# A change to a kernel

A Trainium2 kernel in raw Bass. Each change is traced through the code before it is run; then its result is given, and at the end why.

## The inputs

From the reference program:

~~~python
D_MODEL = 1024
BATCH = 1
SEQ = 256
DEPTH = 1
MIX_WIDTH = D_MODEL
CONV_CH = MIX_WIDTH // 2
RWKV_CH = MIX_WIDTH - CONV_CH
RWKV_HEAD = 64
RWKV_HEADS = RWKV_CH // RWKV_HEAD
CONV_WIDTH = 31
LORA_W = 64
LORA_A = 64
LORA_G = 128
RWKV_PROJ = 3 * RWKV_CH + LORA_W + LORA_A + LORA_G
IN_PROJ = 2 * CONV_CH + RWKV_PROJ
RWKV_SPLITS = [RWKV_CH, 2 * RWKV_CH, 3 * RWKV_CH, 3 * RWKV_CH + LORA_W, 3 * RWKV_CH + LORA_W + LORA_A]
PEER_HEADS = 8
PEER_NKEYS = 128
PEER_EXPERTS = PEER_NKEYS * PEER_NKEYS
PEER_DQ = 256
PEER_TOPK = 16
PEER_CHUNK = 128
RMS_EPS = 1e-6
LN_EPS = 1e-5
GN_EPS = 64e-5
F32 = jnp.float32
HEAD_DIM = 128
DSA_HEADS = 4
MOBA_HEADS = 4
IDX_HEADS = 8
IDX_DIM = 64
DSA_TOPK_MAX = 256
MOBA_BLOCK = 256
MOBA_TOPK = 3
D_FF = -(-8 * D_MODEL // 768) * 256
ROPE_THETA = 10000.0
EPS = 1e-6
NEG = -1e30
DSA_Q_BLOCK = 128
MOBA_Q_BLOCK = 32
DSA_W = DSA_HEADS * HEAD_DIM
MOBA_W = MOBA_HEADS * HEAD_DIM
IN_W = sum(IN_SIZES)
N_MOD = 6
def setup_inputs(seed=0):
    out = dict(first_inputs(seed))
    for name, value in second_inputs(seed + 1).items():
        if name != "x":
            out[name + "_2"] = value
    return out
def setup_inputs(seed=0):
    import zlib
    import numpy as np
    out = dict(_drawn_inputs(seed))
    spreads = {}
    factors = {'norm_mix_g': 4.509,
     'conv_dw_b': 5.268,
     'conv_ln_w': 6.759,
     'conv_ln_b': 6.914,
     'rwkv_w2': 2.905,
     'rwkv_a0': 4.147,
     'rwkv_k_k': 3.416,
     'rwkv_k_a': 3.591,
     'rwkv_gn_w': 7.424,
     'rwkv_gn_b': 7.369,
     'norm_ffn_g': 8.0,
     'g_mix_norm_2': 5.077,
     'g_ffn_norm_2': 4.07,
     'g_q_dsa_2': 8.0,
     'g_k_dsa_2': 8.0,
     'g_q_moba_2': 8.0,
     'g_k_moba_2': 8.0}
    for name, (base, spread) in spreads.items():
        noise = np.random.default_rng([zlib.crc32(name.encode()), seed]).standard_normal(out[name].shape)
        drawn = base * np.exp(spread * noise) if base else spread * noise
        out[name] = __import__('jax').numpy.asarray(drawn.astype(out[name].dtype))
    for name, factor in factors.items():
        out[name] = (out[name] * factor).astype(out[name].dtype)
    return out
~~~

## The kernel

This version passes the check below. Parts that the changes do not touch are left out, as marked.

~~~python
from contextlib import ExitStack
import numpy as np
import concourse.bass as bass
from concourse import mybir
ALU = mybir.AluOpType
ACT = mybir.ActivationFunctionType
F32 = mybir.dt.float32
U32 = mybir.dt.uint32
F32R = mybir.dt.float32r
AX_X = mybir.AxisListType.X
P = 128
D = 1024
KT = D // P
T = 256
TT = T // P
# ... lines 16 to 21 left out
HEADS, NKEYS, TOPK = 8, 128, 16
# ... lines 23 to 30 left out
RING = 4
# ... lines 32 to 49 left out
NCONST = _n
# ... lines 51 to 57 stand in the diff
NSLOTS = _n
KEYS_AT, ROPE_AT, EARLY_ROWS = NSLOTS, NSLOTS + 1, NSLOTS + 2
DECAY = float(np.exp(np.float64(-0.5)))
ORDER_IN = (12, 13, 4, 5, 6, 7, 0, 1, 2, 3, 8, 9, 10, 11)
def shape_constants():
    c = np.zeros((P, NCONST), np.float32)
# ... lines 64 to 98 left out
def build(nc, xT_in, vecs_in, consts_in, slots_in, experts_in, out):
    with ExitStack() as ctx:
        def sb(name, shape, dt=F32):
            return ctx.enter_context(nc.sbuf_tensor(name, shape, dt))
        def sem(name):
            return ctx.enter_context(nc.semaphore(name))
        psum = [ctx.enter_context(nc.psum_tensor(f"bank{i}", [P, 512], F32)) for i in range(8)]
# ... lines 106 to 108 left out
        uT = sb("uT", [P, KT, T])
        mixT = sb("mixT", [P, KT, T])
# ... lines 111 to 113 left out
        mod2 = sb("mod2", [P, 48])
        gain = sb("gain", [P, 4, KT])
# ... lines 116 to 138 left out
        def vcol(name, j=0, n=1):
            return vec[:, VCOL[name] + j:VCOL[name] + j + n]
        ident, ones, bones = cst("ident"), cst("ones"), cst("bones")
        slot_loaded = [sem(f"slot_loaded{i}") for i in range(RING)]
        slot_used = [sem(f"slot_used{i}") for i in range(RING)]
        def slot(n, width=512, kts=KT, rounded=False):
            return (ring_r if rounded else ring)[:, n % RING, 0:kts * width].rearrange("p (k n) -> p k n", k=kts)
        def wait_slot(eng, n):
            eng.wait_ge(slot_loaded[n % RING], 16 * (n // RING + 1))
        def free_slot(ins, n):
            ins.then_inc(slot_used[n % RING], 1)
        def load_slots(eng, first, last):
            for n in range(first, min(last, NSLOTS)):
                if n >= RING:
                    eng.wait_ge(slot_used[n % RING], n // RING)
                w = 2 * CH if n == SLOTS["lora"][0] else SLOT
                eng.dma_start(ring[:, n % RING, 0:w], slots_in[n][:, 0:w]).then_inc(slot_loaded[n % RING], 16)
        def after(name, part=None):
            o, w = SLOTS[name]
            return o + (w if part is None else part) + RING
# ... lines 159 to 167 left out
        seq_v, seq_a, seq_g = sem("seq_v"), sem("seq_a"), sem("seq_g")
        chains = {}
        def chain(key, eng, s):
# ... lines 171 to 173 left out
            return chains[key]
        GV = [(0, [SLOTS["ada"][0] + j for j in range(4)]), (0, [SLOTS["ada_b"][0] + j for j in range(4)]),
              (0, [SLOTS["ada_b"][0] + 4 + j for j in range(4)]), (1, None),
              (1, [SLOTS["mod2b"][0] + j for j in range(4)]), (1, [SLOTS["mod2c"][0] + j for j in range(4)])]
        MOD_BANK = (6, 6, 7, 7, 3, 3)
        gv_out, gv_col = sem("gv_out"), sem("gv_col")
        early_loaded, early_used = [sem(f"early_loaded{j}") for j in range(4)], sem("early_used")
# ... lines 181 to 187 stand in the diff
                if slots is None:
# ... lines 189 to 204 left out
        def act_mod(act, g):
            slots = GV[g][1]
            if slots is None:
                act.wait_ge(early_used, 4)
            else:
                act.wait_ge(slot_used[slots[3] % RING], slots[3] // RING + 1)
            if g:
                act.wait_ge(gv_col, g)
            act.copy(mrow_early if slots is None else mrow, psum[MOD_BANK[g]][:, :]).then_inc(gv_out, 1)
        def pe_mod_cols(pe, g):
            pe.wait_ge(gv_out, g + 1)
            row = mrow_early if GV[g][1] is None else mrow
            for m in range(4):
                ins = pe.matmul(psum[MOD_BANK[g]][:, 0:16].rearrange("p (j m) -> p m j", m=4)[:, m, :],
                                row[:, m * P:(m + 1) * P], ident[:, 0:P:32], start=True, stop=True)
            ins.then_inc(gv_col, 1)
        def dve_mod(dve, g):
            dve.wait_ge(gv_col, g + 1)
            cols, bias = slice(16 * (g % 3), 16 * (g % 3) + 16), ("ada_b", "b_mod_2")[g // 3]
            return dve.tensor_tensor((mod1, mod2)[g // 3][:, cols], psum[MOD_BANK[g]][:, 0:16], vcol(bias, 16 * (g % 3), 16),
                                     ALU.add)
# ... lines 226 to 292 left out
        PLAIN = 2
        def plain_pieces(pe, n, mm):
            wait_slot(pe, n)
            for k in range(KT):
                pe.wait_ge(nm_shift, shifted[0] + k + 1)
                for i in range(PLAIN):
                    ins = pe.matmul(psum[i][:, 0:T], slot(n)[:, k, i * P:(i + 1) * P], uT[:, k, :],
                                    start=(k == 0), stop=(k == KT - 1))
                    if k == KT - 1:
                        ins.then_inc(mm, 1)
# ... lines 303 to 350 left out
        split_hi, split_lo, split_xhi, split_xlo = (sem("split_" + x) for x in ("hi", "lo", "xhi", "xlo"))
# ... lines 352 to 395 left out
            def act_hi(self, act, i):
                if i < len(self.pieces):
                    wait_slot(act, self.pieces[i][0])
                    if i >= self.buffers:
                        act.wait_ge(self.mm, self.pieces[i - self.buffers][3] + 1)
                    act.copy(self.part(i), self.weights(i)).then_inc(self.hi_made, 1)
            def dve_lo(self, dve, i):
                if i < len(self.pieces):
                    dve.wait_ge(self.hi_made, self.base + i + 1)
                    dve.tensor_tensor(self.weights(i, True), self.weights(i), self.part(i),
                                      ALU.subtract).then_inc(self.lo_made, 1)
# ... lines 407 to 638 left out
                v(dve.tensor_scalar(fgsq[:, 0:4], vcol("final_g", 0, 4), 1.0 / D, None, ALU.mult))
                v(dve.tensor_tensor(fgsq[:, 0:4], fgsq[:, 0:4], vcol("final_g", 0, 4), ALU.mult))
                v(dve.tensor_scalar(fgsq[:, 4:8], vcol("final_g", 4, 4), D ** -0.5, None, ALU.mult))
# ... lines 642 to 662 left out
        mean, var, squares = area(7182, T), area(7438, T), uT[:, 0:CT, :]
# ... lines 664 to 676 left out
        SBANKS = 5
# ... lines 678 to 702 left out
        def tiles4(bank, n=C):
            return bank[:, 0:CT * n].rearrange("p (c x) -> p c x", c=CT)
        with nc.Block() as block:
# ... lines 706 to 953 left out
            def _(act):
# ... lines 955 to 998 left out
                for ct in range(CT):
# ... lines 1000 to 1005 stand in the diff
                         **how)
        def residual_block(tag, name, tiles, rhs, gates, load, at, width=512, kts=KT, buffers=6, x_split=None,
                           squares=True, early_rows=False, split=None, following=None):
            ev = sem(tag + "_ev")
# ... lines 1010 to 1012 left out
            with nc.Block() as block:
                @block.sync
                def _(sp):
# ... lines 1016 to 1021 stand in the diff
                    for i in range(len(tiles)):
                        sp3.pe_products(pe, i, psum[i][:, 0:T], wait_x=squares).then_inc(mm, 1)
# ... lines 1024 to 1071 left out
        NHP = 2 * HEADS
# ... lines 1073 to 1083 left out
        ptok = area(0, TT, D)
# ... lines 1085 to 1091 stand in the diff
            return temps[:, at:at + n].rearrange(f"p ({' '.join(names)}) -> p {' '.join(names)}",
# ... lines 1093 to 1097 left out
        best, posu = temp(1728, TT, TOPK), temp(1760, TT, TOPK).bitcast(U32)
# ... lines 1099 to 1106 stand in the diff
        rows_used, dotted, gelued, diag_ready = (sem(x) for x in ("rows_used", "dotted", "gelued", "diag_ready"))
        px_ev, px_mm, px_out, px_sq, px_gsq, px_ms, px_var = (sem("px_" + x) for x in ("ev", "mm", "out", "sq", "gsq",
# ... lines 1109 to 1115 stand in the diff
        def row_of(h, tt, k):
# ... lines 1117 to 1119 left out
        def half_tile(tt):
# ... lines 1121 to 1132 stand in the diff
                load_slots(sp, SLOTS["w_in2"][0], after("w_q"))
# ... lines 1134 to 1146 left out
                                                    ).then_inc(row_loaded[r % GRING], 16)
# ... lines 1148 to 1157 stand in the diff
                        pe.wait_ge(sc_used, h - 1)
                    for tt in range(TT):
                        for p in range(2):
                            ins = pe.matmul(psum[6 + h % 2][:, (2 * tt + p) * NKEYS:(2 * tt + p + 1) * NKEYS],
# ... lines 1162 to 1174 stand in the diff
                              start=(k == 0), stop=(k == KT - 1))
                def out_gsum(tt, k):
                    if k < GSQ_DVE:
                        pe.wait_ge(px_gsq, GSQ_DVE * tt + k + 1)
                    else:
                        pe.wait_ge(px_gsqa, (KT - GSQ_DVE) * tt + k - GSQ_DVE + 1)
                    ins = pe.matmul(psum[1][:, half_tile(tt)], ones, gsq[:, k, half_tile(tt)],
                                    start=(k == 0), stop=(k == KT - 1))
                    if k == KT - 1:
                        ins.then_inc(px_ms, 1)
                pe_mod(pe, 3, 0, 2)
                wait_slot(pe, SLOTS["w_q"][0])
                for k in range(KT):
                    pe.wait_ge(nm_shift, shifted[0] + k + 1)
                    for i in range(PLAIN):
                        ins = pe.matmul(psum[4 + i][:, 0:T], slot(SLOTS["w_q"][0])[:, k, i * P:(i + 1) * P], uT[:, k, :],
# ... lines 1191 to 1208 stand in the diff
                        for k in range(TOPK):
                            r, n = row_of(h, tt, k), tt * TOPK + k
                            if h < HEADS - 2:
                                if n == 4:
                                    piece(2 * h + 4)
                                if n == 12:
# ... lines 1215 to 1231 stand in the diff
                for k in range(KT):
                    out_gsum(1, k)
                pe.sem_inc(nm_ms, 1)
            @block.scalar
            def _(act):
                def best_exp(h):
                    act.wait_ge(tk_best, h + 1)
                    act.activation(picked(prob, h), picked(prob, h), ACT.Exp).then_inc(tk_exp, 1)
# ... lines 1240 to 1251 stand in the diff
                for k in range(KT):
                    act.wait_ge(nm_n, KT * NORMED + k + 1)
                    act.activation(uT[:, k, :], uT[:, k, :], ACT.Identity, bias=mod1[:, 24 + k:25 + k]).then_inc(nm_shift, 1)
                for k in range(0, KT, 2):
# ... lines 1256 to 1274 stand in the diff
                            r, n = row_of(h, tt, k), tt * TOPK + k
                            if h < HEADS - 2:
                                if n == 7:
                                    q_out(2 * h + 4)
                                    wq.act_hi(act, 2 * h + 6 - PLAIN)
# ... lines 1280 to 1293 stand in the diff
                act.wait_ge(rows_used, NROW)
                act.copy(ptok[:, 1, 0:512], psum[2][:, :]).then_inc(px_ev, 1)
                squares(1)
                act.sem_inc(nm_sq, KT)
                for tt in range(TT):
                    act.wait_ge(px_var, 2 * tt + 2)
                    act.activation(roots[:, :, half_tile(tt)], roots[:, :, half_tile(tt)], ACT.Ln).then_inc(px_ln, 1)
# ... lines 1301 to 1304 left out
            def _(dve):
# ... lines 1306 to 1331 left out
                            dve.sem_inc(slot_used[(SLOTS["w_q"][0] + h // 2) % RING], 1)
# ... lines 1333 to 1345 left out
                def cand_step(s, ts=both):
                    t0 = ts.start
                    top_step(s, lambda j: cand[:, t0 + j, :], lambda j: cwork[:, t0 + j, :], lambda j: best[:, t0 + j, :],
                             lambda j: posu[:, t0 + j, :], ts.stop - t0)
# ... lines 1350 to 1372 left out
                def make_diag(h, tt, k):
                    r, at = row_of(h, tt, k), h * TOPK + k
                    dve.wait_ge(gelued, r + 1)
                    if r >= DIAGS:
# ... lines 1377 to 1394 stand in the diff
                                      ALU.add).then_inc(px_var, 1)
                    dve.wait_ge(px_var, 2 * tt + 1)
                    dve.scalar_tensor_tensor(roots[:, 1, half_tile(tt)], roots[:, 0, half_tile(tt)], RMS_EPS,
                                             psum[1][:, half_tile(tt)], ALU.mult, ALU.add).then_inc(px_var, 1)
                dve.wait_ge(nm_rstd, 2 * NORMED + 2)
                for k in range(KT):
# ... lines 1401 to 1409 stand in the diff
                        key_step(0, s, ts)
# ... lines 1411 to 1416 left out
                    for half in range(2):
                        decode(half, 0, ts)
# ... lines 1419 to 1432 stand in the diff
                        for k in range(TOPK):
                            r, n = row_of(h, tt, k), tt * TOPK + k
                            dve.wait_ge(row_loaded[r % GRING], 16 * (r // GRING + 1))
                            dve.tensor_tensor_reduce(rows[:, r % GRING, 0:D], rows[:, r % GRING, 0:D], utok[:, tt, :],
                                                     1.0, 0.0, ALU.mult, ALU.add, hdot[:, r:r + 1]).then_inc(dotted, 1)
# ... lines 1438 to 1473 stand in the diff
        mix2_norm = Norm(gain[:, 2, :], mod2[:, 0:8], roots[:, 1, :])
# ... lines 1475 to 1478 left out
        wi = area(11520, TT, HEADS)
        IDX_SCALE = (8 ** -0.5) * (64 ** -0.5)
        full = slice(0, P)
        def item(kind, s, col, dst, func=ACT.Copy, scale=1.0):
            return kind, s, col, dst, func, scale
        items = [item("feat", 0, i * P, qk[:, i, :]) for i in range(4)]
# ... lines 1485 to 1491 left out
        items += [item("token", 7, tt, vtok[:, 1, tt, :]) for tt in range(TT)]
# ... lines 1493 to 1499 stand in the diff
        tok_hi, tok_lo = sem("tok_hi"), sem("tok_lo")
        TOKENS = (2, 7)
        def act_token(act, s, half):
            n, k = SLOTS["w_in2"][0] + s, slice(4 * half, 4 * half + 4)
            wait_slot(act, n)
            act.copy(whi[:, k, :], slot(n)[:, k, :]).then_inc(tok_hi, 1)
        def dve_token(dve, s, half):
            n, k = SLOTS["w_in2"][0] + s, slice(4 * half, 4 * half + 4)
            dve.wait_ge(tok_hi, 2 * TOKENS.index(s) + half + 1)
            dve.tensor_tensor(slot(n, rounded=True)[:, k, :], slot(n)[:, k, :], whi[:, k, :],
                              ALU.subtract).then_inc(tok_lo, 1)
        cos, sin = (rope[:, 0:T], rope[:, 512:512 + T]), (rope[:, T:512], rope[:, 512 + T:1024])
# ... lines 1512 to 1546 left out
        with nc.Block() as block:
# ... lines 1548 to 1557 stand in the diff
# ... lines 1558 to 1560 left out
                        elif old == "flip":
                            pe.wait_ge(hr["read"], TURNS.index(i) + 1)
# ... lines 1563 to 1581 left out
                def index_scores(j):
                    tt, h = j // HEADS, j % HEADS
                    half = slice(64 * (h % 2), 64 * (h % 2) + 64)
                    bank = aux_bank("score", j)
# ... lines 1586 to 1601 stand in the diff
# ... lines 1602 to 1605 left out
                    else:
                        for k in range(KT):
                            if k % 4 == 0:
                                pe.wait_ge(tok_lo, 2 * TOKENS.index(s) + k // 4 + 1)
# ... lines 1610 to 1616 stand in the diff
# ... lines 1617 to 1619 left out
# ... lines 1620 to 1628 stand in the diff
                        act.wait_ge(hr["nrm"], 2 * p - 6)
                    act.activation(rs[:, p % 4], pair(p), ACT.Square).then_inc(hr["sq"], 1)
# ... lines 1631 to 1644 left out
                for n, (kind, s, col, dst, func, scale) in enumerate(items):
                    if kind == "feat" and n >= PLAIN:
# ... lines 1647 to 1655 stand in the diff
# ... lines 1656 to 1660 left out
# ... lines 1661 to 1666 stand in the diff
# ... lines 1667 to 1709 left out
                    dve.scalar_tensor_tensor(xT[:, k, :], xT[:, k, :], vcol("final_g", k), roots[:, 0, :],
                                             ALU.mult, ALU.mult)
                dve.wait_ge(rope_loaded, 16)
                for n in range(NITEM):
# ... lines 1714 to 1723 left out
# ... lines 1724 to 1729 stand in the diff
# ... lines 1730 to 1739 left out
# ... lines 1740 to 1746 stand in the diff
        at = {x: sem("at_" + x) for x in ("s", "sm", "max", "exp", "rec", "p", "t", "pT", "o", "oT")}
# ... lines 1748 to 1750 left out
# ... lines 1751 to 1757 stand in the diff
                    b, h, tt, w = what(n)
                    if n >= 3:
                        pe.wait_ge(at["sm"], n - 2)
                    pe.matmul(psum[n % 3][:, 0:w], qk[:, 8 * b + h, tt * P:(tt + 1) * P], qk[:, 8 * b + 4 + h, 0:w],
                              start=True, stop=True).then_inc(at["s"], 1)
# ... lines 1763 to 1780 left out
                for n in range(NI + 3):
                    if n < NI:
                        scores(n)
                    if 2 <= n < NI + 2:
# ... lines 1785 to 1799 stand in the diff
                    if n < NI:
# ... lines 1801 to 1810 left out
                    if n:
# ... lines 1812 to 1814 left out
# ... lines 1815 to 1822 stand in the diff
                v(dve.scalar_tensor_tensor(gain[:, 3, :], mod2[:, 32:40], 1.0, vcol("g_ffn_norm_2", 0, 8), ALU.add, ALU.mult))
            @block.scalar
            def _(act):
                for n in range(NI + 3):
# ... lines 1827 to 1837 left out
                    if n >= 3:
# ... lines 1839 to 1847 stand in the diff
        if STOP == "attn":
            return
        o2 = residual_split("o2", "w_out2", eight, KT, merged, 0, buffers=5, x_at=11552,
                            own=(sem("o2_hi"), sem("o2_lo")))
# ... lines 1852 to 1972 left out
def kernel(**inputs):
# ... lines 1974 to 1980 left out
    def tiles(n, a):
        k = a.shape[0] // P
        slots[n, :, 0:k * a.shape[1]] = a.reshape(k, P, -1).transpose(1, 0, 2).reshape(P, -1)
    def fill(name, a, width=512):
        s0, n = SLOTS[name]
        for s in range(n):
            tiles(s0 + s, a[:, s * width:(s + 1) * width])
    def group(at, a):
        for j in range(4):
            tiles(at + j, a[2 * P * j:2 * P * (j + 1)])
    ada, mod2 = w["ada_w"][0], w["w_mod_2"][0]
    group(SLOTS["ada"][0], ada[:, 0:2048])
    group(SLOTS["ada_b"][0], ada[:, 2048:4096])
    group(SLOTS["ada_b"][0] + 4, ada[:, 4096:])
    group(EARLY_ROWS, mod2[:, 0:2048])
    group(SLOTS["mod2b"][0], mod2[:, 2048:4096])
    group(SLOTS["mod2c"][0], mod2[:, 4096:])
    wi = w["w_in"][0]
    order = [8 + i for i in ORDER_IN] + [4, 5, 6, 7, 0, 1, 2, 3]
    wi = np.concatenate([wi[:, i * P:(i + 1) * P] for i in order] + [np.zeros((D, 2 * P), np.float32)], axis=1)
# ... lines 2001 to 2012 left out
    slots[KEYS_AT, :, 0:2048] = w["peer_sub_keys"][0].reshape(16, NKEYS, P).transpose(2, 0, 1).reshape(P, -1)
    wi = w["w_in_2"][0]
    s = SLOTS["w_in2"][0]
    for j in range(4):
# ... lines 2017 to 2024 stand in the diff
    tiles(SLOTS["w_br"][0] + 1, w["w_br_moba_2"][0])
# ... lines 2026 to 2042 left out
~~~

## The check

Each version is built for the chip and then run in the instruction-level simulator with its race detector on. The run must end, and the outputs must be finite and agree with the reference within bounds. A version can fail by a data race, a semaphore race, a deadlock, NaN or inf, wrong values, a read of memory that it has not written, or a refusal by the build. The simulator fills memory that was never written with NaN and refuses most reads of bytes that still belong to an earlier tile.

## Change 1, to the kernel above

~~~diff
--- before.py
+++ after.py
@@ -51,7 +51,7 @@
 SLOTS = {}
 _n = 0
 for _name, _w in [("ada", 4), ("w_in", 1), ("lora", 1), ("w_in_b", 5), ("convw", 1), ("ada_b", 8), ("w_out", 2), ("w_q", 4),
-                  ("w_in2", 12), ("mod2b", 4), ("mod2c", 4), ("w_br", 2), ("w_out2", 2),
+                  ("w_in2", 10), ("mod2b", 4), ("gates", 2), ("mod2c", 4), ("w_br", 2), ("w_out2", 2),
                   ("w_gu", 11), ("w_down", 8)]:
     SLOTS[_name] = (_n, _w)
     _n += _w
@@ -181,7 +181,7 @@
         EARLY_AT = ARENA - GRING * 2 * D
         early = area(EARLY_AT, 4, SLOT)
         mrow = area(ARENA - 512, 512)
-        mrow_early = area(10752, 512)
+        mrow_early = uT[:, 0:2, :].rearrange("p a t -> p (a t)")
         def pe_mod(pe, g, first, last):
             which, slots = GV[g]
             for k in range(first, last):
@@ -1000,6 +1000,7 @@
                     act.activation(mixT[:, ct, :], mixT[:, ct, :], ACT.Silu, bias=vcol("conv_ln_b", ct))
         if STOP == "rwkv":
             return
+        keys_loaded = sem("keys_loaded")
         def residual_split(tag, name, tiles, kts, rhs, at, width=512, **how):
             s0 = SLOTS[name][0]
             return Split([(s0 + s, width, col, i) for i, (s, col) in enumerate(tiles)], kts, rhs, at, sem(tag + "_mm"),
@@ -1016,6 +1017,9 @@
                     if early_rows:
                         for j in range(4):
                             sp.dma_start(early[:, j, :], slots_in[EARLY_ROWS + j]).then_inc(early_loaded[j], 16)
+                        sp.wait_ge(split_xlo, sp3.xbase + KT // 2)
+                        sp.dma_start(mixT[:, :, :].rearrange("p a t -> p (a t)"), slots_in[KEYS_AT][:, 0:2 * HEADS * NKEYS]
+                                     ).then_inc(keys_loaded, 16)
                     load_slots(sp, *load)
                 @block.tensor
                 def _(pe):
@@ -1085,7 +1089,7 @@
         roots = mixT[:, 0:2, :]
         gsq = area(2048, KT, T)
         keys = mixT[:, :, :].rearrange("p a (b k) -> p (a b) k", k=NKEYS)
-        temps = uT[:, :, :].rearrange("p a t -> p (a t)")
+        temps = area(4096, 2048)
         def temp(at, *shape):
             n = int(np.prod(shape))
             names = "abcd"[:len(shape)]
@@ -1099,8 +1103,8 @@
         half_u, half_f = temp(1792, TT, TOPK).bitcast(U32), temp(1824, TT, TOPK)
         pick = temp(1856, 2, TT, TOPK)
         den = temp(1920, TT, 1)
-        wq_mm, wq_ev, ut_mm, ut_ev = sem("wq_mm"), sem("wq_ev"), sem("ut_mm"), sem("ut_ev")
-        keys_loaded, mod2_read = sem("keys_loaded"), sem("mod2_read")
+        wq_mm, wq_ev, wq_ev1, ut_mm, ut_ev = (sem(x) for x in ("wq_mm", "wq_ev", "wq_ev1", "ut_mm", "ut_ev"))
+        mod2_read = sem("mod2_read")
         sc_mm, sc_used, tk_ready, tk_best, tk_exp, tk_expert = (
             sem(x) for x in ("sc_mm", "sc_used", "tk_ready", "tk_best", "tk_exp", "tk_expert"))
         row_loaded = [sem(f"row_loaded{j}") for j in range(GRING)]
@@ -1109,7 +1113,7 @@
                                                                                        "ms", "var"))
         PLAIN = 2
         wq = Split([(SLOTS["w_q"][0] + i // 4, 512, (i % 4) * P, i) for i in range(PLAIN, NHP)], KT, uT, 2048, wq_mm,
-                   buffers=4)
+                   buffers=2, x_at=6144)
         NORMED = norms[0] - 1
         def q_tile(i):
             return slot(SLOTS["w_q"][0] + i // 4)[:, 0:TT, (i % 4) * P:(i % 4 + 1) * P]
@@ -1121,12 +1125,13 @@
             return slice(tt * P, tt * P + P)
         px_gsqa, px_ln = sem("px_gsqa"), sem("px_ln")
         GSQ_DVE = 4
+        px_part = sem("px_part")
+        partial = mixT[:, 2, :].rearrange("p (j t) -> p j t", j=2)
+        LATER = 6
         TILE0_DONE = row_of(HEADS - 1, 0, TOPK - 1) + 1
         with nc.Block() as block:
             @block.sync
             def _(sp):
-                sp.dma_start(mixT[:, :, :].rearrange("p a t -> p (a t)"), slots_in[KEYS_AT][:, 0:NHP * NKEYS]
-                             ).then_inc(keys_loaded, 16)
                 load_slots(sp, after("w_out"), SLOTS["w_in2"][0])
                 last = NROW - 1
                 sp.wait_ge(row_loaded[last % GRING], 16 * (last // GRING + 1))
@@ -1148,10 +1153,14 @@
             @block.tensor
             def _(pe):
                 def piece(i):
-                    pe.wait_ge(wq_ev, i - 1)
+                    pe.wait_ge(wq_ev, max(1, i - 2))
+                    if i == 3:
+                        pe.wait_ge(wq_ev1, 1)
                     wq.pe_products(pe, i - PLAIN, psum[4 + i % 2][:, 0:T]).then_inc(wq_mm, 1)
                 def scores(h):
-                    pe.wait_ge(wq_ev, 2 * h + 2)
+                    pe.wait_ge(wq_ev, 2 * h + 1)
+                    if h == 0:
+                        pe.wait_ge(wq_ev1, 1)
                     if h == 0:
                         pe.wait_ge(keys_loaded, 16)
                     if h >= 2:
@@ -1162,13 +1171,18 @@
                                             q_tile(2 * h + p)[:, tt, :], keys[:, 2 * h + p, :],
                                             start=True, stop=True)
                     ins.then_inc(sc_mm, 1)
-                def out_flips(tt):
+                def out_flips(tt, first=0, last=4):
                     pe.wait_ge(px_ev, 2 * tt + 2)
-                    for b in range(4):
+                    for b in range(first, last):
                         for k in (2 * b, 2 * b + 1):
                             ins = pe.transpose(psum[4 + b][:, (k % 2) * T + tt * P:(k % 2) * T + (tt + 1) * P],
                                                ptok[:, tt, k * P:(k + 1) * P], ident)
                         ins.then_inc(px_mm, 1)
+                def first_sums():
+                    pe.wait_ge(px_part, 2)
+                    for j in range(2):
+                        ins = pe.matmul(psum[j][:, half_tile(0)], ones, partial[:, j, :], start=True, stop=True)
+                    ins.then_inc(px_ms, 1)
                 def out_sum(tt, k):
                     pe.wait_ge(px_sq, KT * tt + k + 1)
                     pe.matmul(psum[0][:, half_tile(tt)], ones, uT[:, k, half_tile(tt)],
@@ -1191,18 +1205,17 @@
                                         start=(k == 0), stop=(k == KT - 1))
                         if k == KT - 1:
                             ins.then_inc(wq_mm, 1)
+                scores(0)
+                pe_mod(pe, 3, 2, KT)
+                for k in range(KT):
                     for tt in range(TT):
                         ins = pe.transpose(psum[2 * tt + k // 4][:, (k % 4) * P:(k % 4 + 1) * P],
                                            uT[:, k, half_tile(tt)], ident)
                     if k % 4 == 3:
                         ins.then_inc(ut_mm, 1)
-                scores(0)
-                pe_mod(pe, 3, 2, KT)
                 piece(2)
                 piece(3)
                 pe_mod_cols(pe, 3)
-                pe.wait_ge(mod2_read, 1)
-                scores(1)
                 pe.wait_ge(ut_ev, 2 * TT)
                 for h in range(HEADS):
                     for tt in range(TT):
@@ -1215,17 +1228,18 @@
                                     piece(2 * h + 5)
                                 if n == 20:
                                     scores(h + 2)
-                            if h == HEADS - 1 and n == 20:
-                                out_flips(0)
-                            if h == HEADS - 1 and 23 <= n < 31:
-                                out_sum(0, n - 23)
-                                out_gsum(0, n - 23)
+                            if h == 0 and n == 3:
+                                pe.wait_ge(mod2_read, 1)
+                                scores(1)
+                            if h == HEADS - 1 and n in (19, 20):
+                                out_flips(0, 2 * (n - 19), 2 * (n - 18))
                             pe.wait_ge(diag_ready, r + 1)
                             for half in range(2):
                                 ins = pe.matmul(psum[2 * tt + half][:, :], diag[:, r % DIAGS, :],
                                                 rows[:, r % GRING, D + 512 * half:D + 512 * half + 512],
                                                 start=(h == 0 and k == 0), stop=(h == HEADS - 1 and k == TOPK - 1))
                             ins.then_inc(rows_used, 1)
+                first_sums()
                 out_flips(1)
                 for k in range(KT):
                     out_sum(1, k)
@@ -1240,12 +1254,12 @@
                 def q_out(i):
                     act.wait_ge(wq_mm, i + 1)
                     act.copy(q_tile(i), psum[4 + i % 2][:, 0:T].rearrange("p (a b) -> p a b", a=TT)).then_inc(wq_ev, 1)
-                def squares(tt):
-                    for k in range(KT):
+                def squares(tt, first=0, last=KT):
+                    for k in range(first, last):
                         act.wait_ge(px_out, KT * tt + k + 1)
                         act.activation(uT[:, k, half_tile(tt)], xT[:, k, half_tile(tt)], ACT.Square,
                                        scale=D ** -0.5).then_inc(px_sq, 1)
-                    for k in range(GSQ_DVE, KT):
+                    for k in range(max(first, GSQ_DVE), last):
                         act.activation(gsq[:, k, half_tile(tt)], xT[:, k, half_tile(tt)], ACT.Square,
                                        scale=fgsq[:, k:k + 1]).then_inc(px_gsqa, 1)
                 ffn_norm.act_rstd(act)
@@ -1256,19 +1270,19 @@
                     act.wait_ge(nm_shift, shifted[0] + k + 2)
                     wq.act_x_pair(act, k)
                 shifted[0] += KT
+                q_out(0)
                 wq.act_hi(act, 0)
-                q_out(0)
-                q_out(1)
+                wq.act_hi(act, 1)
                 for n in range(2 * TT):
                     act.wait_ge(ut_mm, n // 2 + 1)
                     act.copy(utok[:, n % 2, 512 * (n // 2):512 * (n // 2) + 512],
                              psum[2 * (n % 2) + n // 2][:, :]).then_inc(ut_ev, 1)
-                for i in range(1, 4):
-                    wq.act_hi(act, i)
+                act_mod(act, 3)
                 q_out(2)
                 q_out(3)
-                act_mod(act, 3)
                 best_exp(0)
+                wq.act_hi(act, 2)
+                wq.act_hi(act, 3)
                 for h in range(HEADS):
                     for tt in range(TT):
                         for k in range(TOPK):
@@ -1280,14 +1294,14 @@
                                 if n == 15:
                                     q_out(2 * h + 5)
                                     wq.act_hi(act, 2 * h + 7 - PLAIN)
-                            if h < HEADS - 1 and n == 20:
+                            if h < HEADS - 1 and n == (20 if h else 20 + LATER):
                                 best_exp(h + 1)
                             if h == HEADS - 1 and n == 18:
                                 act.wait_ge(rows_used, TILE0_DONE)
                                 for half in range(2):
                                     act.copy(ptok[:, 0, 512 * half:512 * half + 512], psum[half][:, :]).then_inc(px_ev, 1)
-                            if h == HEADS - 1 and n == 22:
-                                squares(0)
+                            if h == HEADS - 1 and 23 <= n < 27:
+                                squares(0, 2 * (n - 23), 2 * (n - 22))
                             act.wait_ge(dotted, r + 1)
                             act.activation(hgel[:, r:r + 1], hdot[:, r:r + 1], ACT.Gelu).then_inc(gelued, 1)
                 act.preload_act_table_set("natural_log_exp_and_others")
@@ -1377,18 +1391,25 @@
                         dve.wait_ge(rows_used, r - DIAGS + 1)
                     dve.tensor_scalar(diag[:, r % DIAGS, :], ident, hgel[:, r:r + 1], prob[:, tt, at:at + 1],
                                       ALU.mult, ALU.mult).then_inc(diag_ready, 1)
-                def add_out(tt):
-                    for k in range(KT):
+                def add_out(tt, first=0, last=KT):
+                    for k in range(first, last):
                         dve.wait_ge(px_mm, 4 * tt + k // 2 + 1)
                         dve.scalar_tensor_tensor(xT[:, k, half_tile(tt)],
                                                  psum[4 + k // 2][:, (k % 2) * T + tt * P:(k % 2) * T + (tt + 1) * P],
                                                  mod1[:, 40 + k:41 + k], xT[:, k, half_tile(tt)],
                                                  ALU.mult, ALU.add).then_inc(px_out, 1)
-                def gain_squares(tt):
-                    for k in range(GSQ_DVE):
+                def gain_squares(tt, first=0, last=GSQ_DVE):
+                    for k in range(first, last):
                         dve.wait_ge(px_out, KT * tt + k + 1)
                         dve.scalar_tensor_tensor(gsq[:, k, half_tile(tt)], xT[:, k, half_tile(tt)], fgsq[:, k:k + 1],
                                                  xT[:, k, half_tile(tt)], ALU.mult, ALU.mult).then_inc(px_gsq, 1)
+                def first_partial(j):
+                    dve.wait_ge(px_sq, KT)
+                    if j:
+                        dve.wait_ge(px_gsq, GSQ_DVE)
+                        dve.wait_ge(px_gsqa, KT - GSQ_DVE)
+                    dve.tensor_reduce(partial[:, j, :], (gsq if j else uT)[:, :, half_tile(0)].rearrange("p k t -> p t k"),
+                                      AX_X, ALU.add).then_inc(px_part, 1)
                 def variances(tt):
                     dve.wait_ge(px_ms, tt + 1)
                     dve.tensor_scalar(roots[:, 0, half_tile(tt)], psum[0][:, half_tile(tt)], RMS_EPS, None,
@@ -1401,9 +1422,8 @@
                     dve.scalar_tensor_tensor(uT[:, k, :], xT[:, k, :], gain[:, 1, k:k + 1], rstd[:],
                                              ALU.mult, ALU.mult).then_inc(nm_n, 1)
                 wq.dve_x(dve)
-                wq.dve_lo(dve, 0)
-                dve.wait_ge(ut_mm, TT)
-                dve.wait_ge(split_xlo, wq.xbase + KT // 2)
+                dve.wait_ge(wq_mm, 2)
+                dve.tensor_copy(q_tile(1), psum[5][:, 0:T].rearrange("p (a b) -> p a b", a=TT)).then_inc(wq_ev1, 1)
                 for tt in range(TT):
                     ts = slice(tt, tt + 1)
                     for s in range(5):
@@ -1419,14 +1439,9 @@
                         decode(half, 1, ts)
                     experts(0, ts)
                     if tt == 0:
+                        wq.dve_lo(dve, 0)
                         wq.dve_lo(dve, 1)
-                dve_mod(dve, 3).then_inc(mod2_read, 1)
-                wq.dve_lo(dve, 2)
-                wq.dve_lo(dve, 3)
                 gates(0)
-                dve.wait_ge(mod2_read, 1)
-                v(dve.scalar_tensor_tensor(gain[:, 2, :], mod2[:, 8:16], 1.0, vcol("g_mix_norm_2", 0, 8), ALU.add, ALU.mult))
-                v(dve.tensor_tensor(gain[:, 2, :], gain[:, 2, :], vcol("final_g", 0, 8), ALU.mult))
                 before = None
                 for h in range(HEADS):
                     for tt in range(TT):
@@ -1438,36 +1453,50 @@
                             if before:
                                 make_diag(*before)
                             before = (h, tt, k)
+                            if h == HEADS - 1 and n >= 30:
+                                make_diag(*before)
+                                before = None
                             if h == HEADS - 1:
-                                if n == 21:
-                                    add_out(0)
-                                if n == 22:
-                                    gain_squares(0)
+                                if 21 <= n < 25:
+                                    add_out(0, 2 * (n - 21), 2 * (n - 20))
+                                if n in (25, 26):
+                                    gain_squares(0, 2 * (n - 25), 2 * (n - 24))
+                                if n in (27, 29):
+                                    first_partial((n - 27) // 2)
                                 continue
-                            if 1 <= n <= 5:
-                                key_step(h + 1, n - 1)
-                            if n == 6:
+                            if h == 0 and n == 1:
+                                dve_mod(dve, 3).then_inc(mod2_read, 1)
+                            if h == 0 and n in (2, 3):
+                                wq.dve_lo(dve, n)
+                            if h == 0 and n == 4:
+                                dve.wait_ge(mod2_read, 1)
+                                v(dve.scalar_tensor_tensor(gain[:, 2, :], mod2[:, 8:16], 1.0, vcol("g_mix_norm_2", 0, 8),
+                                                           ALU.add, ALU.mult))
+                                v(dve.tensor_tensor(gain[:, 2, :], gain[:, 2, :], vcol("final_g", 0, 8), ALU.mult))
+                            m = n if h else n - LATER
+                            if 1 <= m <= 5:
+                                key_step(h + 1, m - 1)
+                            if m == 6:
                                 candidates()
-                            if 7 <= n <= 11:
-                                cand_step(n - 7)
-                            if n == 12:
+                            if 7 <= m <= 11:
+                                cand_step(m - 7)
+                            if m == 12:
                                 shares(h + 1)
-                            if 13 <= n <= 16:
-                                decode((n - 13) // 2, (n - 13) % 2)
-                            if n == 17:
+                            if 13 <= m <= 16:
+                                decode((m - 13) // 2, (m - 13) % 2)
+                            if m == 17:
                                 experts(h + 1)
                             if n == 18:
                                 wq.dve_lo(dve, 2 * h + 6 - PLAIN)
                             if n == 22:
                                 wq.dve_lo(dve, 2 * h + 7 - PLAIN)
-                            if n == 24:
+                            if m == 24:
                                 gates(h + 1)
-                make_diag(*before)
-                variances(0)
                 dve.wait_ge(rows_used, NROW)
                 dve.tensor_copy(ptok[:, 1, 512:1024], psum[3][:, :]).then_inc(px_ev, 1)
                 add_out(1)
                 gain_squares(1)
+                variances(0)
                 variances(1)
         if STOP == "peer":
             return
@@ -1493,7 +1522,8 @@
         items += [item("feat", 8 + i // 4, (i % 4) * P, sgate[:, i, :], ACT.Sigmoid) for i in range(16)]
         i2_mm, i2_ev = sem("i2_mm"), sem("i2_ev")
         i2_feat = [n for n, it in enumerate(items) if it[0] == "feat"]
-        wi2 = Split([(SLOTS["w_in2"][0] + items[n][1], 512, items[n][2], n) for n in i2_feat[PLAIN:]], KT, uT, 11552, i2_mm,
+        W2 = [SLOTS["w_in2"][0] + i for i in range(10)] + [SLOTS["gates"][0], SLOTS["gates"][0] + 1]
+        wi2 = Split([(W2[items[n][1]], 512, items[n][2], n) for n in i2_feat[PLAIN:]], KT, uT, 11552, i2_mm,
                     buffers=4, x_at=17696)
         whi = area(21792, KT, CH, rounded=True)
         rope, rope_loaded = area(25900, 1792), sem("rope_loaded")
@@ -1548,10 +1578,9 @@
             @block.sync
             def _(sp):
                 sp.dma_start(rope, slots_in[ROPE_AT][:, 0:1792]).then_inc(rope_loaded, 16)
-                load_slots(sp, after("w_q"), after("w_in2"))
+                load_slots(sp, after("w_q"), after("gates"))
             @block.tensor
             def _(pe):
-                s0 = SLOTS["w_in2"][0]
                 def aux_bank(kind, j):
                     m = AUX[kind, j]
                     if m >= 4:
@@ -1586,16 +1615,16 @@
                     pe.wait_ge(hr["fin"], TURNS.index(NPAIR + NQI - 1) + 1)
                     pe.matmul(bank[:, 0:width[tt]], qki[half, h // 2, tt * P:(tt + 1) * P], qki[half, 4, 0:width[tt]],
                               start=True, stop=True).then_inc(hr["mm"], 1)
-                plain_pieces(pe, s0, i2_mm)
+                plain_pieces(pe, W2[0], i2_mm)
                 pe.wait_ge(rope_loaded, 16)
                 for n, (kind, s, col, *_) in enumerate(items):
                     if n < PLAIN:
                         continue
                     if items[n - 1][1] != s:
-                        wait_slot(pe, s0 + s)
-                    if n >= 4:
-                        pe.wait_ge(i2_ev, n - 3)
-                    bank, w = psum[n % 4], slot(s0 + s)
+                        wait_slot(pe, W2[s])
+                    if n >= 3:
+                        pe.wait_ge(i2_ev, n - 2)
+                    bank, w = psum[n % 3], slot(W2[s])
                     cols = slice(col * P, (col + 1) * P)
                     if kind == "feat":
                         ins = wi2.pe_products(pe, i2_feat.index(n) - PLAIN, bank[:, 0:T])
@@ -1610,7 +1639,7 @@
                             xh, xl = wi2.xh[:, k, cols], wi2.xl[:, k, cols]
                             pe.matmul(bank[:, :], xh, whi[:, k, :], start=(k == 0), stop=False)
                             pe.matmul(bank[:, :], xl, whi[:, k, :], start=False, stop=False)
-                            ins = pe.matmul(bank[:, :], xh, slot(s0 + s, rounded=True)[:, k, :], start=False,
+                            ins = pe.matmul(bank[:, :], xh, slot(W2[s], rounded=True)[:, k, :], start=False,
                                             stop=(k == KT - 1))
                     ins.then_inc(i2_mm, 1)
                     if n in SUM_AFTER:
@@ -1620,9 +1649,13 @@
                     if FIRST_SCORE <= n < FIRST_SCORE + HEADS:
                         index_scores(2 * (n - FIRST_SCORE))
                         index_scores(2 * (n - FIRST_SCORE) + 1)
+                    if n in (29, 31, 33, 37):
+                        k = 2 * (29, 31, 33, 37).index(n)
+                        pe_mod(pe, 4, k, k + 2)
+                    if n == 39:
+                        pe_mod_cols(pe, 4)
             @block.scalar
             def _(act):
-                s0 = SLOTS["w_in2"][0]
                 def squares(p):
                     act.wait_ge(i2_ev, LAST_OF[p] + 1)
                     if p >= 4:
@@ -1647,9 +1680,9 @@
                         wi2.act_hi(act, i2_feat.index(n) - PLAIN + LEAD)
                     act.wait_ge(i2_mm, n + 1)
                     if n == NITEM - 1 or items[n + 1][1] != s:
-                        act.sem_inc(slot_used[(s0 + s) % RING], 1)
+                        act.sem_inc(slot_used[W2[s] % RING], 1)
                     of = {"feat": T, "token": CH, "weight": HEADS}[kind]
-                    act.activation(dst, psum[n % 4][:, 0:of], func, scale=scale).then_inc(i2_ev, 1)
+                    act.activation(dst, psum[n % 3][:, 0:of], func, scale=scale).then_inc(i2_ev, 1)
                     if n in LAST_OF:
                         squares(LAST_OF.index(n))
                     if n in ROOT_AFTER:
@@ -1661,6 +1694,8 @@
                     if FIRST_SCORE < n <= FIRST_SCORE + HEADS:
                         positive(2 * (n - FIRST_SCORE) - 2)
                         positive(2 * (n - FIRST_SCORE) - 1)
+                    if n == 38:
+                        act_mod(act, 4)
             @block.vector
             def _(dve):
                 v = chain("v", dve, seq_v)
@@ -1724,6 +1759,8 @@
                     if FIRST_SCORE < n <= FIRST_SCORE + HEADS:
                         accumulate(2 * (n - FIRST_SCORE) - 2)
                         accumulate(2 * (n - FIRST_SCORE) - 1)
+                    if n == 41:
+                        dve_mod(dve, 4)
                     if n > FIRST_SCORE + HEADS:
                         top_round(n - FIRST_SCORE - HEADS - 1)
                 for r in range(NITEM - FIRST_SCORE - HEADS - 1, DSA_TOPK // 8):
@@ -1740,7 +1777,6 @@
         br_mm, br_ev, br_t = sem("br_mm"), sem("br_ev"), sem("br_t")
         wbr = Split([(SLOTS["w_br"][0] + n // 8, D, (n % 8) * P, n) for n in range(16)], 4, mixT, 19840, br_mm)
         NI = 16
-        mod4_read = sem("mod4_read")
         sm = area(18224, 4, T)
         pT = area(19248, 2, T)
         nmax, psm, rsm = area(19760, NI), area(19776, NI), area(19792, NI)
@@ -1751,7 +1787,7 @@
         with nc.Block() as block:
             @block.sync
             def _(sp):
-                load_slots(sp, after("w_in2"), after("mod2c"))
+                load_slots(sp, after("gates"), after("mod2c"))
             @block.tensor
             def _(pe):
                 def scores(n):
@@ -1785,15 +1821,10 @@
                         flips(n - 2)
                     if n >= 3:
                         values(n - 3)
-                    if 1 <= n < 5:
-                        pe_mod(pe, 4, 2 * n - 2, 2 * n)
-                    if n == 7:
-                        pe_mod_cols(pe, 4)
-                    if n == 9:
-                        pe.wait_ge(mod4_read, 1)
-                    if 9 <= n < 9 + KT:
-                        pe_mod(pe, 5, n - 9, n - 8)
-                pe_mod_cols(pe, 5)
+                    if 2 <= n < 2 + KT:
+                        pe_mod(pe, 5, n - 2, n - 1)
+                    if n == 12:
+                        pe_mod_cols(pe, 5)
             @block.vector
             def _(dve):
                 for n in range(NI + 1):
@@ -1815,8 +1846,6 @@
                         dve.wait_ge(at["rec"], m + 1)
                         dve.tensor_scalar(sm[:, m % 4, 0:w], sm[:, m % 4, 0:w], rsm[:, m:m + 1], None,
                                           ALU.mult).then_inc(at["p"], 1)
-                    if n == 8:
-                        dve_mod(dve, 4).then_inc(mod4_read, 1)
                 wbr.dve_prime(dve)
                 v = chain("v", dve, seq_v)
                 v(dve_mod(dve, 5))
@@ -1839,9 +1868,7 @@
                         b, h, tt, w = what(n - 3)
                         act.wait_ge(at["o"], n - 2)
                         act.copy(mixT[:, 4 * b + h, tt * P:(tt + 1) * P], psum[6 + (n - 3) % 2][:, 0:P]).then_inc(at["oT"], 1)
-                    if n == 5:
-                        act_mod(act, 4)
-                    if n == NI + 1:
+                    if n == 11:
                         act_mod(act, 5)
                     if 13 <= n < 16:
                         wbr.act_prime(act, n - 13, n - 12)
@@ -2017,8 +2044,10 @@
         tiles(s + j, wi[:, j * 512:(j + 1) * 512])
     tiles(s + 4, np.concatenate([wi[:, 2048:2112], wi[:, 2048:2120],
                                         np.zeros((D, 376), np.float32)], axis=1))
-    for j in range(7):
+    for j in range(5):
         tiles(s + 5 + j, wi[:, 2120 + j * 512:2120 + (j + 1) * 512])
+    tiles(SLOTS["gates"][0], wi[:, 2120 + 5 * 512:2120 + 6 * 512])
+    tiles(SLOTS["gates"][0] + 1, wi[:, 2120 + 6 * 512:])
     consts, rope = shape_constants()
     slots[ROPE_AT] = rope
     tiles(SLOTS["w_br"][0], w["w_br_dsa_2"][0])
~~~

### Trace

1. The diff, in order.
   - SLOTS: `w_in2` 12→10, new `gates` (2) after `mod2b`.
   - `mrow_early` moves into uT[0:2]. The keys DMA moves to the earlier residual block, behind `split_xlo`. `temps` moves to area 4096.
   - `wq` takes buffers=2, x_at=6144; `wq_ev1`, `px_part`, `partial` (mixT[:,2]) and LATER=6 are new.
   - PE: new waits in `piece` and `scores`, `out_flips` in parts, `first_sums`, transposes moved, scores(1) at n=3.
   - ACT: `squares` in parts, `act_hi`, `act_mod` and `best_exp` moved.
   - DVE: q_tile(1) copy, `first_partial`, later head-1 steps, `variances(0)` moved.
   - w_in2 block: `W2` slot list, loads to after("gates"), banks n % 3, modulation group 4 inside.
   - Attention: group 4 removed, group 5 moved. Host: tiles moved to `gates`.

2. Do the q counts agree? ACT gives `wq_ev` 1 for q0, 2 for q2, 3 for q3, hence i for every q_i with i ≥ 2; q1 is on `wq_ev1`. piece(4) waits 2, so q2 has left bank 4. piece(3) waits 1 and `wq_ev1` 1. scores(1) waits 3, q3. These agree.

3. Do two weight buffers suffice? Parts 0 and 1 fill 2048..4095 at 1024 words each; temps fill 4096..6143, and x still starts at 6144. `act_hi(2)` waits `wq_mm` 3, piece 2's product, given after `dve_lo(0)`. That low part follows `experts(0)` for tile 0, which needs scores(0) only on the printed lines. PE gives scores(0) before piece(2). At head 0, DVE makes low parts 2 and 3 at n=2 and 3, and PE wants piece(4) at n=4. No cycle here.

4. Does `mrow_early` overwrite live uT? `act_mod(act, 3)` waits `early_used` 4, which follows `pe_mod(pe, 3, 2, KT)`. On PE that follows scores(0), which waits `wq_ev1`, raised by DVE after `wq.dve_x`. ACT has also waited `ut_mm` 2 for the transposes. The uT readers are ordered before the write.

5. The keys DMA waits `split_xlo` at xbase+4, all x pairs of `sp3`, so the split's reads of mixT are over. Other readers of mixT in the left-out lines of that block cannot be decided.

6. Last head. PE flips banks 4,5 at n=19 and 6,7 at n=20; ACT's tile-0 copies are at n=18. DVE adds k=0,1 at n=21 through k=6,7 at n=24; ACT squares them at n=23..26. `gain_squares` takes n=25,26 and the partials n=27 and 29. At n=26 ACT waits `px_out` 8 from DVE n=24, whose diagonal needs gelu 23 and no later one. At n=30, DVE makes diagonals 29 and 30, then 31 at n=31; none is dropped. `px_ms` reaches 1 in `first_sums`, 2 at `out_gsum(1,7)`.

7. What does moving `variances(0)` release? It used to precede `add_out(1)`, so out_sum(1,·), which needs `px_sq` 9 and upward, could not start before it. Now DVE raises `px_out` 9..16 first, then reads `psum[0][:, half_tile(0)]` and bank 1 after only `px_ms` 1. PE may write half_tile(1) of those banks then. Columns are disjoint, but the Trainium skill's PSUM page puts collisions at bank × quadrant whatever the columns. Nothing printed orders this pair, so an overlap is possible, though timing decides it.

8. Head 0 modulation: DVE reads bank 7 at n=1 and raises `mod2_read`; PE waits for it at n=3 before scores(1) writes bank 7. Shifted steps: `shares(1)` at n=18, `best_exp(1)` at n=26, `gates(1)` at n=30. The order holds.

9. Slot numbers: 4+1+1+5+1+8+2+4 = 26, so w_in2 is 26..35, mod2b 36..39, gates 40 and 41. W2[9]=35, W2[10]=40. The sync queue runs `load_slots` in rising n: 38, 39, 40. Load 39 waits `slot_used[3]` ≥ 39//4 = 9. Slots of residue 3 are 3, 7, ..., 35, nine of them, so slot 35 must be freed first. Load 40 also wants `slot_used[0]` ≥ 10, slot 36, freed by `pe_mod` at n=29.

10. Who frees slot 35? Only ACT, with `act.sem_inc(slot_used[W2[s] % RING], 1)` at the last s=9 item, after `act.wait_ge(i2_mm, n + 1)`. Earlier in that same iteration stands `wi2.act_hi(act, i2_feat.index(n) - PLAIN + LEAD)`. The sgate features are consecutive, four per s, so this call at the last s=9 item, or an earlier one, is for the first s=10 piece whenever LEAD is at least 1. `act_hi` begins with `wait_slot(act, self.pieces[i][0])`, here slot 40: `slot_loaded[0]` ≥ 16·11 = 176.

11. Can load 40 be issued without that ACT increment? Load 39 stands before it on one sync queue and its `eng.wait_ge` blocks the queue; no other engine loads slots in the printed block. ACT waits for slot 40, sync waits for slot 35's release, and that release stands later on ACT. Formerly s=10 was slot 36 and needed only slot 32 and, by queue order, slots before it; the new four-slot insertion removes that margin. LEAD's value is in left-out lines; its use as an offset ahead of the current piece makes zero unlikely. The cycle does not depend on timing.

12. Other items: banks n % 3 with `i2_ev` n-2 free the previous user, and bank 3 is left for group 4. In attention, group 5 runs n=2..9, ACT copies at n=11 and PE transposes at n=12; group 4 was read in the earlier block. Host tiles match W2.

13. Two findings remain. The bank sharing of step 7 comes earlier in time but needs an overlap; the slot cycle of steps 9–11 stops every schedule with a positive LEAD. The forecast is a hang in the w_in2 block, with a bank conflict as the alternative.

Verdict before the run: it deadlocks (chance of passing: 10 in 100).

### Result

The version failed with a data race.

~~~text
PsumBankConflict: PSUM bank conflict (core 0): DVE READ(bank0) and the earlier PE WRITE(bank0) both use PSUM bank 0, partitions 0-31, and nothing orders them: the earlier instruction is PE instruction #2795 and engine DVE is only synchronized with PE instructions through #2793.
Prior Instruction I-5665 :  PE Matmult wait:S[px_sq]>=10 out=[dt.float32@bank0_set+128:[[512, 128], [1, 128]]] in=[dt.float32@uT_set+384:[[2048, 128], [1, 128]], dt.float32@con_set+128:[[1104, 128], [1, 128]]] start_tensor_calc=False stop_tensor_calc=False tile_size=(128, 128) tile_position=(0, 0) 
Current Instruction I-8556 : DVE TensorScalarPtr wait:S[px_ms]>=1 out=[dt.float32@mixT_set:[[2048, 128], [1, 128]]] in=[dt.float32@bank0_set:[[512, 128], [1, 128]], 0.000001] op0=AluOpType.add reverse0=False op1=AluOpType.bypass reverse1=False apply_transpose=False is_tensor_scalar_addr=False is_scalar_tensor_tensor=False is_tensor_tensor_scan=False negate_second_output=False  update:S[px_var]++1
~~~

## Trying a fix

Step 7 found it: `variances(0)` reads bank 0 on DVE after only `px_ms` 1, while PE's `out_sum(1, 1)` (`px_sq` 10) writes its other half; both need `px_ms` 2. Steps 9 to 11 hold too: load 39 blocks load 40, so the gates loads must precede it.

~~~diff
--- before.py
+++ after.py
@@ -1412,5 +1412,5 @@
                                       AX_X, ALU.add).then_inc(px_part, 1)
                 def variances(tt):
-                    dve.wait_ge(px_ms, tt + 1)
+                    dve.wait_ge(px_ms, TT)
                     dve.tensor_scalar(roots[:, 0, half_tile(tt)], psum[0][:, half_tile(tt)], RMS_EPS, None,
                                       ALU.add).then_inc(px_var, 1)
@@ -1579,5 +1579,8 @@
             def _(sp):
                 sp.dma_start(rope, slots_in[ROPE_AT][:, 0:1792]).then_inc(rope_loaded, 16)
-                load_slots(sp, after("w_q"), after("gates"))
+                load_slots(sp, after("w_q"), W2[10] - 1)
+                load_slots(sp, W2[10], W2[11] + 1)
+                load_slots(sp, W2[10] - 1, W2[10])
+                load_slots(sp, W2[11] + 1, after("gates"))
             @block.tensor
             def _(pe):
~~~

`px_ms` 2 follows `out_gsum(1, 7)`, so PE has finished with banks 0 and 1 before either variance, and `add_out(1)` still comes first. Loads 40 and 41 need slots 36 and 37, freed by PE at n=29 and 31; load 39 then waits for ACT's n=34 and serves PE's n=37. Each slot is still loaded once. The chief risk is `mrow` lying over live data in the w_in2 block, since `ARENA` is left out. Chance of passing: 68 in 100.

The patched version passed the check.

The pass confirms that waiting for `px_ms` 2 orders both variance reads after the tile-1 sums; the patched version was not run on a chip. It cures the conflict and gives up starting tile 0's variance before those sums have ended. "both need `px_ms` 2" is too strong: reading before `add_out(1)` would also do. The load order was not tested alone, and its hang and item numbers rest on left-out lines, so "Steps 9 to 11 hold too" says more than the printed code shows.

## Why change 1 failed

The rule is that of the Trainium skill's PSUM page: two engines collide per bank × quadrant, disjoint columns included. On a chip, accesses that overlap would end with status 1004 and mostly wrong data for the reader.

Before the change, `variances(0)` stood ahead of `add_out(1)`. Both reads then preceded the first tile-1 `px_out`, so PE's writes followed them through ACT or through DVE's own `px_gsq`.

The trace in hindsight. Step 7 found the pair and the missing order, but added "timing decides it". Step 13 then ranked it below the hang because it "needs an overlap". That was assumed. The detector objects to a missing order, and this block runs before the w_in2 block, so the printed waits were enough to put the race first.

The first run stopped before the block in which steps 9 to 11 forecast a hang. Its slot numbers recount correctly: 35 is the ninth slot of residue 3, and load 40 stands behind load 39. It still rests on the unprinted `LEAD`.

The patched version issues loads 40 and 41 before load 39, so its pass does not show whether the old order would have hung. In the new order load 40 waits for slot 36, which PE frees in `pe_mod`, and no longer for ACT's release of slot 35.

To carry over. When a PSUM read is moved past the instructions whose increments let another engine write the same bank, check that the read still waits for those writes, or that they still wait for the read itself or for a compute instruction or drain that follows it on its engine, by bank × quadrant and not by column. Rank an unordered pair in an earlier block ahead of a hang in a later one.
